# A change to a kernel

A Trainium2 kernel in raw Bass. Each change is traced through the code before it is run; then its result is given, and at the end why.

## The inputs

From the reference program:

~~~python
D_MODEL = 1024
BATCH = 1
SEQ = 1024
DEPTH = 1
DEC_BATCH = 8
DEC_SEQ = 4
PAST_LEN = 8192
PAGE_SIZE = 128
CONV_WIDTH = D_MODEL // 2
CONV_GROUPS = 4
CONV_K = 3
DN_HEADS = 4
DN_HEAD_DIM = D_MODEL // 8
DN_WIDTH = DN_HEADS * DN_HEAD_DIM
DN_CONV_K = 4
DN_CHUNK = 64
PEER_HEADS = 8
PEER_NKEYS = 128
PEER_TOPK = 16
PEER_QDIM = 128
PEER_HALF = PEER_QDIM // 2
PEER_EXPERTS = PEER_NKEYS * PEER_NKEYS
PEER_BLOCK = 256
EPS = 1e-6
SPLIT_SIZES = (CONV_WIDTH, CONV_WIDTH, CONV_WIDTH, 3 * DN_WIDTH, DN_WIDTH, DN_HEADS, DN_HEADS, 2 * D_MODEL)
IN_WIDTH = 3 * CONV_WIDTH + 4 * DN_WIDTH + 2 * DN_HEADS + 2 * D_MODEL
kernel_name = "hybrid_conv_deltanet_peer_step"
_drawn_inputs = setup_inputs
def setup_inputs(seed: int = 0) -> dict:
    key = jax.random.key(seed)
    ks = jax.random.split(key, 24)
    f32 = jnp.float32
    nrm = lambda k, shp, s: jax.random.normal(k, shp, f32) * s
    return {
        "x_prompt": nrm(ks[0], (BATCH, SEQ, D_MODEL), 1.0),
        "x_sample": nrm(ks[1], (DEC_BATCH, DEC_SEQ, D_MODEL), 1.0),
        "state_conv_a": nrm(ks[2], (DEPTH, DEC_BATCH, CONV_K - 1, CONV_WIDTH), 1.0),
        "state_conv_qkv": nrm(ks[3], (DEPTH, DEC_BATCH, DN_CONV_K - 1, 3 * DN_WIDTH), 1.0),
        "state_delta": nrm(ks[4], (DEPTH, DEC_BATCH, DN_HEADS, DN_HEAD_DIM, DN_HEAD_DIM), 0.3),
        "g_norm_mix": 1.0 + nrm(ks[5], (DEPTH, D_MODEL), 0.02),
        "w_in": nrm(ks[6], (DEPTH, D_MODEL, IN_WIDTH), D_MODEL ** -0.5),
        "w_conv_a": nrm(ks[7], (DEPTH, CONV_K, CONV_WIDTH), CONV_K ** -0.5),
        "w_conv_qkv": nrm(ks[8], (DEPTH, DN_CONV_K, 3 * DN_WIDTH), DN_CONV_K ** -0.5),
        "a_log": jnp.log(jax.random.uniform(ks[9], (DEPTH, DN_HEADS), f32, 1.0, 16.0)),
        "dt_bias": nrm(ks[10], (DEPTH, DN_HEADS), 0.1),
        "g_dn_norm": 1.0 + nrm(ks[11], (DEPTH, DN_HEAD_DIM), 0.02),
        "w_out_a": nrm(ks[12], (DEPTH, CONV_WIDTH, D_MODEL), CONV_WIDTH ** -0.5),
        "w_out_dn": nrm(ks[13], (DEPTH, DN_WIDTH, D_MODEL), DN_WIDTH ** -0.5),
        "w_o": nrm(ks[14], (DEPTH, D_MODEL, D_MODEL), D_MODEL ** -0.5),
        "g_norm_ffn": 1.0 + nrm(ks[15], (DEPTH, D_MODEL), 0.02),
        "w_query": nrm(ks[16], (DEPTH, D_MODEL, PEER_HEADS * PEER_QDIM), D_MODEL ** -0.5),
        "sub_keys": nrm(ks[17], (DEPTH, 2, PEER_HEADS, PEER_NKEYS, PEER_HALF), PEER_HALF ** -0.5),
        "expert_u": nrm(ks[18], (DEPTH, PEER_EXPERTS, D_MODEL), D_MODEL ** -0.5),
        "expert_v": nrm(ks[19], (DEPTH, PEER_EXPERTS, D_MODEL), 0.5),
        "g_norm_final": 1.0 + nrm(ks[20], (D_MODEL,), 0.02),
    }
def setup_inputs(seed=0):
    import zlib
    import numpy as np
    out = dict(_drawn_inputs(seed))
    spreads = {}
    factors = {'dt_bias': 2.712, 'g_dn_norm': 3.359, 'g_norm_final': 2.947}
    for name, (base, spread) in spreads.items():
        noise = np.random.default_rng([zlib.crc32(name.encode()), seed]).standard_normal(out[name].shape)
        drawn = base * np.exp(spread * noise) if base else spread * noise
        out[name] = __import__('jax').numpy.asarray(drawn.astype(out[name].dtype))
    for name, factor in factors.items():
        out[name] = (out[name] * factor).astype(out[name].dtype)
    return out
~~~

## The kernel

This version passes the check below. Parts that the changes do not touch are left out, as marked.

~~~python
from contextlib import ExitStack
import numpy as np
import concourse.bass as bass
from concourse import mybir
F32 = mybir.dt.float32
F32R = mybir.dt.float32r
BF16 = mybir.dt.bfloat16
F16 = mybir.dt.float16
U32 = mybir.dt.uint32
ALU = mybir.AluOpType
ACT = mybir.ActivationFunctionType
AX = mybir.AxisListType
ds = bass.ds
P = 128
D = 1024
KD = D // P
SEQ = 1024
NSEQ, SLEN = 8, 4
TS = NSEQ * SLEN
T = SEQ + TS
TH = T // 3
NT = SEQ // P
# ... lines 23 to 28 left out
NKEYS = 128
# ... lines 30 to 35 left out
GE = 4
NG = NKEYS // GE
EARLY = 2
LATE = GE - EARLY
NE = NG * EARLY
SEL_E, WM_E = 4, 2
E0 = SEL_E * (SEQ // P + 1)
GSCALE = 2.0 ** 15
WT = 48
WS = 8
# ... lines 46 to 49 left out
def constants():
# ... lines 51 to 54 left out
    def rows(x):
# ... lines 56 to 58 left out
    parts = {"ident": lo == hi, "ones": np.ones((P, P)),
# ... lines 60 to 70 left out
    parts["seqcol"] = np.tile(seq.reshape(1, -1), (P, 1))
    parts["seqrow"] = rows(seq.T)
    parts["sel"] = np.repeat(lo == np.arange(H)[None], P, axis=1)
    at, where = 0, {}
# ... lines 75 to 78 left out
CONSTANTS, CONST_AT = constants()
NCST = CONSTANTS.shape[1]
# ... lines 81 to 87 left out
def program(nc, xT, wall, small, keys, cst, histq, hista, s_in, u_blk, v_blk,
            yT, convq_out, conva_out, sp_out, ss_out, w_dram, q_dram, act_dram):
    with ExitStack() as ctx:
        def sem(name):
            return ctx.enter_context(nc.semaphore(name))
        BASE = -(-nc.sbuf_base // 64) * 64
        arena = ctx.enter_context(nc.sbuf_tensor("arena", [P, (229344 - BASE) // 4 - 8], F32))
        def at(off, name, shape, dt=F32):
            size = int(np.prod(shape[1:])) * (2 if dt in (BF16, F16) else 4)
            assert off % 4 == 0 and BASE + off + size <= 229344, (name, off, size)
            return nc.alloc_sbuf_tensor_at(name, list(shape), dt, offset=BASE + off, align_bytes=4)
        ROW = 4 * T
        XH = at(0, "XH", [P, KD, T], F32R)
        XL = at(8 * ROW, "XL", [P, KD, T], F32R)
        ring = 16 * ROW
        RAW = at(ring, "RAW", [P, 2, D])
        WH = at(ring + 8192, "WH", [P, 2, D], F32R)
        WL = at(ring + 16384, "WL", [P, 2, D], F32R)
        c0 = ring + 24576
        C = at(c0, "C", [P, NCST])
        SW = at(c0 + 4 * NCST, "SW", [P, NSMALL])
        gb_tok = at(c0 + 4 * NCST + 4 * NSMALL, "gb_tok", [P, NT + 1, 8])
        r1 = c0 + 4 * NCST + 4 * NSMALL + 288
# ... lines 111 to 116 stand in the diff
        pad = at(r1, "pad", [P, 2, PADQ])
        cy = at(r1 + 8 * PADQ, "cy", [P, 2, PADQ])
        hist = at(r1 + 16 * PADQ, "hist", [P, NQ, NSEQ, HQ])
        new_q = at(r1 + 16 * PADQ + 4 * NQ * 24, "new_q", [P, NQ, NSEQ + 1, HQ])
        ab = at(r3 + 4 * ROW, "ab", [H, 4, T])
        betaT = at(r4, "betaT", [H, T])
        sq2 = at(r1, "sq2", [P, 2, T])
        rn2 = at(r1 + 2 * ROW, "rn2", [P, 2, T])
        DN1 = at(r1, "DN1", [P, 16, 512])
        DN2 = at(r3 + 4 * ROW, "DN2", [P, 8, 512])
        S = at(r4 + ROW, "S", [P, H, P])
        SS = at(r3 + 4 * ROW, "SS", [P, NSEQ, H, P])
        kbgm = at(r1 + 12 * 2048, "kbgm", [P, H, NSEQ, TS])
        qdm = at(r1 + 14 * 2048, "qdm", [P, H, NSEQ, TS])
        gbt = at(r4 + ROW + 2112, "gbt", [P, 2, 8])
        gsc = at(r4 + ROW + 2048, "gsc", [P, 2, 4])
        ekd = at(r4 + ROW + 2080, "ekd", [P, 2, 4])
        zs = at(r1, "zs", [P, 2, T])
        on = at(r1 + 2 * ROW, "on", [P, 2, T])
# ... lines 136 to 172 left out
        gsum = small_at("gsum", [P, HP])
        iota_b = small_at("iota_b", [P, TOPK], BF16)
        dstart = small_at("dstart", [P, TOPK], BF16)
# ... lines 176 to 189 stand in the diff
        VRAW = at(r2 + 8 * ROW, "VRAW", [P, 4, GE * P])
# ... lines 191 to 197 stand in the diff
            return C[0:rows, a:a + n]
        def thirds(ap):
            return ap.rearrange("p (a b) -> p a b", a=3)
        def pset(s, rows=P):
            return PS[0:rows, 3 * s:3 * s + 3, 0:TH]
        in_c, in_x, in_w = sem("in_c"), sem("in_x"), sem("in_w")
        raw_in = [sem("raw_in0"), sem("raw_in1")]
        hi_done, lo_done, unit_done = sem("hi_done"), sem("lo_done"), sem("unit_done")
# ... lines 206 to 208 left out
        def split_hi(act, n, slot, reads, before):
            act.wait_ge(raw_in[slot], reads)
            if before is not None:
                act.wait_ge(unit_done, before)
            act.activation(WH[:, slot, :], RAW[:, slot, :], ACT.Copy).then_inc(hi_done, 1)
        def split_lo(dve, count, slot):
# ... lines 215 to 232 stand in the diff
            act.wait_ge(r["mm"], KD)
# ... lines 234 to 240 stand in the diff
                    mm = pe.matmul(PS[:, t, 0:TH], const("ones"), sq[:, k % 2, t * TH:t * TH + TH],
                                   start=k == 0, stop=k == KD - 1)
                mm.then_inc(r["mm"], 1)
        xt_done, xh_done, xl_done = sem("xt_done"), sem("xh_done"), sem("xl_done")
        def norm_act(act, base):
            for k in range(KD):
                act.wait_ge(xt_done, base + k + 1)
                act.activation(XH[:, k, :], xt[:, k % 2, :], ACT.Copy).then_inc(xh_done, 1)
        hist_in, hist_a_in, state_in = sem("hist_in"), sem("hist_a_in"), sem("state_in")
        free_q, evac_q, hist_set, conv_q, silu_q, newq_set = (sem(n) for n in (
            "free_q", "evac_q", "hist_set", "conv_q", "silu_q", "newq_set"))
        out_q, out_a, out_s = sem("out_q"), sem("out_a"), sem("out_s")
        out_y = [sem("out_y0"), sem("out_y1")]
        ab_a, ab_v, ab_p, ab_t = sem("ab_a"), sem("ab_v"), sem("ab_p"), sem("ab_t")
        l2_sq, l2_mm, l2_ln, l2_rn, l2_done = (sem(n) for n in ("l2_sq", "l2_mm", "l2_ln", "l2_rn", "l2_done"))
        zeroed = sem("zeroed")
        dn_in, dn_bc, dn_b, dn_dt, dn_eg, dn_d, dn_e, dn_f, dn_g, dn_bt, dn_x, dn_xs, dn_tt, dn_t = (sem(f"dn_{n}") for n in (
            "in", "bc", "b", "dt", "eg", "d", "e", "f", "g", "bt", "x", "xs", "tt", "t"))
        dn_ks, dn_r, dn_v, dn_vs, dn_o, dn_os, dn_ds, dn_st = (sem(f"dn_{n}") for n in (
            "ks", "r", "v", "vs", "o", "os", "ds", "st"))
        dn_m, dn_vm = sem("dn_m"), sem("dn_vm")
        free_c, silu_z, on_done, oh_h, c_hist, bc_done, bh_done, bl_done = (sem(n) for n in (
            "free_c", "silu_z", "on_done", "oh_h", "c_hist", "bc_done", "bh_done", "bl_done"))
        ol_done = sem("ol_done")
        ya_done, newa_set = sem("ya_done"), sem("newa_set")
        sig_done, y_read, m_done, mh_done, ml_done = (sem(n) for n in ("sig_done", "y_read", "m_done", "mh_done", "ml_done"))
        xr_in = [sem("xr_in0"), sem("xr_in1")]
        free_h, free_w = sem("free_h"), sem("free_w")
        keys_in, qst_in, sel_mm, sel_sc, sel_read, sel_b, sel_e, sel_g, sel_t, sel_done = (sem(f"sel_{n}") for n in (
            "keys", "q", "mm", "sc", "read", "b", "e", "g", "t", "done"))
        q_out = [sem("q_out0"), sem("q_out1")]
# ... lines 272 to 278 stand in the diff
        v_in = [sem(f"v_in{k}") for k in range(4)]
        u_hi, u_lo, u_mm, a_gelu, a_mul, a_hi, a_lo = (sem(n) for n in (
            "u_hi", "u_lo", "u_mm", "a_gelu", "a_mul", "a_hi", "a_lo"))
        v_hi, v_lo, v_mm, acc_done = (sem(n) for n in ("v_hi", "v_lo", "v_mm", "acc_done"))
        y_row = sem("y_row")
# ... lines 284 to 287 left out
        def dnh(u, k, w=P, rows=P):
            return dn(u, k)[0:rows, 0:H * w].rearrange("p (h c) -> p h c", h=H)
        def bank(b, w=P, rows=P):
            return PS[0:rows, b, 0:H * w].rearrange("p (h c) -> p h c", h=H)
# ... lines 292 to 297 stand in the diff
        LEVELS = 7
        LEVELS_S = 2
        @block.sync
        def _(sp):
            sp.dma_start(C[:, :], cst).then_inc(in_c, 16)
            sp.dma_start(SW[:, :], small).then_inc(in_w, 16)
            sp.dma_start(HID[:, :, :], xT).then_inc(in_x, 16)
            for n in range(2):
                sp.dma_start(RAW[:, n, :], wall[n]).then_inc(raw_in[n], 16)
            with sp.Fori(0, (NBLK - 3) // 2) as i:
                for r in range(2):
                    sp.wait_ge(lo_done, 2 * i + (r + 1))
                    sp.dma_start(RAW[:, r, :], wall[ds(2 * i + (r + 2), 1)].rearrange("n p c -> (n p) c")
                                 ).then_inc(raw_in[r], 16)
            sp.wait_ge(lo_done, NBLK - 2)
            sp.dma_start(RAW[:, 0, :], wall[NBLK - 1]).then_inc(raw_in[0], 16)
            for r in range(2):
                sp.sem_inc(e_out[r], 16)
            for r in range(2):
                sp.wait_ge(lo_done, NBLK - r)
                sp.dma_start(RAW[:, r, :], u_blk[r]).then_inc(e_in[r], 16)
            with sp.Fori(0, NE // 2 - 1) as i:
                for r in range(2):
# ... lines 321 to 333 stand in the diff
            sp.dma_start(GW[:, :, :], w_dram[0]).then_inc(gw_in, 16)
            for r in range(2):
                sp.wait_ge(e_out[r], 16 * (NE // 2 + 1))
            for r in range(2):
                sp.dma_start(AS[:, r, :], act_dram[r]).then_inc(as_in[r], 16)
            with sp.Fori(0, NG - 1) as i:
                for r in range(2):
                    sp.wait_ge(u_lo, 2 * i + (r + 1))
                    sp.dma_start(RAW[:, r, :], u_blk[ds(2 * i + (NE + 2 + r), 1)].rearrange("n p c -> (n p) c")
                                 ).then_inc(u_in[r], 16)
                for r in range(2):
                    sp.wait_ge(s_lo, 2 * i + (r + 1))
                    sp.dma_start(AS[:, r, :], act_dram[ds(2 * i + (2 + r), 1)].rearrange("n p c -> (n p) c")
                                 ).then_inc(as_in[r], 16)
                sp.wait_ge(a_mul, 2 * i + 2)
# ... lines 349 to 356 left out
        def _(pool):
# ... lines 358 to 398 left out
            for j in range(KD):
                if j >= 2:
                    pool.wait_ge(free_h, j + 1)
                pool.dma_start(xr[:, j % 2, :], xT[:, j, :]).then_inc(xr_in[j % 2], 16)
            pool.wait_ge(xl_done, 2 * KD)
            pool.dma_start(KEYS[:, :, :], keys).then_inc(keys_in, 16)
            pool.iota(iota_b[:, :], pattern=[[1, TOPK]], base=0, channel_multiplier=0,
# ... lines 406 to 411 left out
            pool.dma_start(qst[:, :, :], q_dram[:, :, 0:P]).then_inc(qst_in, 16)
            with pool.Fori(0, NT - 1) as i:
                pool.wait_ge(sel_mm, i + 1)
# ... lines 415 to 421 stand in the diff
                pool.wait_ge(w_out[b], 16 * (NWB // 2 + 1))
            for s in range(4):
                pool.dma_start(VRAW[:, s, :], v_blk[s]).then_inc(v_in[s], 16)
            with pool.Fori(0, 2 * NG - 1) as i:
                for s in range(4):
                    pool.wait_ge(v_lo, 4 * i + (s + 1))
                    pool.dma_start(VRAW[:, s, :], v_blk[ds(4 * i + (4 + s), 1)].rearrange("n p c -> (n p) c")
                                   ).then_inc(v_in[s], 16)
            pool.wait_ge(out_a, 16)
# ... lines 431 to 437 stand in the diff
            act.drain().then_inc(silu_q, 2)
            with act.Fori(0, NQ // 2) as i:
                for r in range(2):
                    split_hi(act, None, 1 - r, 16 * i + (16 + 16 * r), 2 * i + (r + 1))
                    act.wait_ge(newq_set, 2 * i + (r + 1))
                    act.wait_ge(unit_done, 2 * i + (r + 2))
                    act.activation(pad[:, r, HQ:HQ + 2 * TH].rearrange("p (a b) -> p a b", a=2),
                                   PS[:, 3 * r:3 * r + 2, 0:TH], ACT.Copy)
                    act.activation(pad[:, r, HQ + 2 * TH:HQ + SEQ], PS[:, 3 * r + 2, 0:SEQ - 2 * TH], ACT.Copy)
                    act.activation(
                        pad[:, r, HQ + SEQ:PADQ].rearrange("p (s c) -> p s c", s=NSEQ)[:, :, HQ:HQ + SLEN],
                        PS[:, 3 * r + 2, SEQ - 2 * TH:TH].rearrange("p (s c) -> p s c", s=NSEQ), ACT.Copy
# ... lines 450 to 490 left out
            def dn_scaled(u, n, w):
                act.wait_ge(dn_e, n)
                for h in range(H):
                    act.activation(dnh(u, VB, P, w)[:, h, :], PS[0:w, 3 * u, h * P:h * P + P], ACT.Copy,
                                   scale=gbt[0:w, u, H + h:H + h + 1])
                    ins = act.activation(dnh(u, KDEC, P, w)[:, h, :], PS[0:w, 6 + u, h * P:h * P + P], ACT.Copy,
# ... lines 497 to 547 left out
            with act.Fori(0, KD // 2) as i:
                for q in range(2):
                    for r in range(3):
# ... lines 551 to 553 left out
                        if r < 2:
                            if r == 0:
                                act.wait_ge(m_done, 2 * i + (q + 1))
                            act.wait_ge(unit_done, 8 * i + filled(B_Y + 4 * q + r))
                            act.activation(thirds(sig[:, r, :]), pset(1 - r), ACT.Sigmoid).then_inc(sig_done, 1)
            act.wait_ge(m_done, KD + 1)
            act.wait_ge(unit_done, filled(unit_of(B_O - 1)))
            for k in range(KD):
                act.activation(XH[:, k, :], HID[:, k, :], ACT.Copy).then_inc(mh_done, 1)
            with act.Fori(0, KD // 2) as i:
                for r in range(2):
# ... lines 565 to 572 stand in the diff
                n = B_WQ + j
                if n + 1 < NBLK:
                    split_hi(act, n + 1, (n + 1) % 2, 16 * ((n + 1) // 2 + 1), filled(unit_of(n - 1)))
                if j >= 2:
                    act.wait_ge(q_out[j % 2], 16 * (j // 2))
                act.wait_ge(unit_done, filled(unit_of(n)))
                act.activation(thirds(qrow[:, j % 2, :]), pset(n % 2), ACT.Copy).then_inc(free_w, 1)
            def e_split(slot, used, reads):
                act.wait_ge(e_in[slot], reads)
                act.wait_ge(e_mm, used)
                act.activation(WH[:, slot, :], RAW[:, slot, :], ACT.Copy).then_inc(e_hi, 1)
            def e_block(n, slot, reads, more=True):
                if more:
# ... lines 586 to 596 stand in the diff
            sel_scores()
            def sel_act(i, last):
                for r in range(SEL_E):
                    e_block(SEL_E * i + r, r % 2, 16 * (SEL_E // 2) * i + 16 * (r // 2 + 1))
                    if r == 0 and not last:
# ... lines 602 to 610 left out
            act.drain().then_inc(w_evac, 2)
# ... lines 612 to 642 left out
            def group_act(g, last):
                act.wait_ge(v_mm, 8 * g + 2)
                for e in range(EARLY):
                    act.wait_ge(s_mul, 2 * g + (e + 1))
                    act.activation(AH[:, e, :], AS[:, e, :], ACT.Copy).then_inc(s_hi, 1)
                for d in range(2):
                    v_split(d, 32 * g + 16, 8 * g + (d + 1))
                for c in range(LATE):
                    act.wait_ge(u_mm, 2 * g + (c + 1))
                    act.activation(thirds(AF[:, EARLY + c, :]), pset(c), ACT.Gelu).then_inc(a_gelu, 1)
                    if c == 0 and not last:
                        u_split(0, 16 * g + 32, 2 * g + 1)
                    act.wait_ge(a_mul, 2 * g + (c + 1))
                    act.activation(AH[:, EARLY + c, :], AF[:, EARLY + c, :], ACT.Copy).then_inc(a_hi, 1)
                if not last:
                    u_split(1, 16 * g + 32, 2 * g + 2)
                for d in range(2, 8):
                    v_split(d, 32 * g + 16 * (d // 4 + 1), 8 * g + (d + 1))
# ... lines 661 to 680 stand in the diff
            pe.wait_ge(ab_v, 1)
            for t in range(NT + 1):
                w = P if t < NT else TS
                for k, src in enumerate((ab[:, 3, :], betaT[:, :])):
                    mm = pe.matmul(PS[0:w, 6, 8 * t + H * k:8 * t + H * k + H], src[:, t * P:t * P + w],
                                   C[0:H, 0:H], start=True, stop=True)
            mm.then_inc(ab_p, 1)
            def norms(first, last):
                for c in range(first, last):
# ... lines 690 to 692 left out
                    for t in range(3):
                        mm = pe.matmul(PS[:, 3 * (c % 2) + t, 0:TH], const("ones"),
                                       sq2[:, c % 2, t * TH:t * TH + TH], start=True, stop=True)
                    mm.then_inc(l2_mm, 1)
            norms(0, 2 * H)
            def mm4(out, lhs, rhs, start=True, stop=True):
                for h in range(H):
                    ins = pe.matmul(out(h), lhs(h), rhs(h), start=start, stop=stop)
# ... lines 701 to 733 left out
            with pe.Fori(0, NPAIR) as i:
# ... lines 735 to 743 left out
                for u in range(2):
# ... lines 745 to 749 left out
                    for h in range(H):
                        pe.matmul(bank(3 * u)[:, h, :], S[:, h, :], dnh(u, QD)[:, h, :], start=True, stop=False)
                        mm = pe.matmul(bank(3 * u)[:, h, :], dnh(u, VN)[:, h, :], dnh(u, QKT)[:, h, :], start=False, stop=True)
# ... lines 753 to 761 left out
            for h in range(H):
                for s in range(NSEQ):
                    mm = pe.matmul(PS[0:TS, 6, h * P:h * P + P], kbgm[:, h, s, :], SS[:, s, h, :],
# ... lines 765 to 770 left out
            for h in range(H):
                for s in range(NSEQ):
                    pe.matmul(bank(0, TS)[:, h, :], SS[:, s, h, :], qdm[:, h, s, :], start=s == 0, stop=False)
                mm = pe.matmul(bank(0, TS)[:, h, :], dnh(0, VN, P, TS)[:, h, :], dnh(0, QKT, TS, TS)[:, h, :],
# ... lines 775 to 786 left out
            with pe.Fori(0, (B_Y - B_Z) // 2) as i:
                for r in range(2):
                    pe.wait_ge(lo_done, 2 * i + (B_Z + r + 1))
                    pe.wait_ge(free_c, 2 * i + (r + 1))
                    products(pe, 1 - r, 1 - r, XH, XL).then_inc(unit_done, 1)
            pe.wait_ge(ol_done, H)
            pe.wait_ge(bl_done, H)
            with pe.Fori(0, KD // 2) as i:
                for q in range(2):
                    for r in range(2):
                        pe.wait_ge(lo_done, 6 * i + (B_Y + 3 * q + r + 1))
                        pe.wait_ge(y_read, 4 * i + (2 * q + r + 1))
                        products(pe, (1 + q + r) % 2, 1 - r, XH, XL).then_inc(unit_done, 1)
                    pe.wait_ge(lo_done, 6 * i + (B_Y + 3 * q + 3))
                    pe.wait_ge(sig_done, 4 * i + (2 * q + 1))
# ... lines 802 to 842 stand in the diff
            pe.drain().then_inc(e_mm, 2)
            sel_scores(0)
# ... lines 845 to 854 stand in the diff
                    pe.wait_ge(w_evac, 12 * i + (s + 1))
                    for t in range(WS):
                        for k in range(2):
                            mm = pe.matmul(PS[:, 2 * (s % 2) + t // 4, (t % 4) * P:(t % 4) * P + P],
# ... lines 859 to 896 stand in the diff
                dve.wait_ge(r["rn"], 1)
                def low(k):
                    dve.wait_ge(xh_done, base + k + 1)
                    dve.tensor_tensor(XL[:, k, :], xt[:, k % 2, :], XH[:, k, :].bitcast(F32),
                                      ALU.subtract).then_inc(xl_done, 1)
                for k in range(KD):
                    if k >= 2:
                        dve.drain()
                    dve.scalar_tensor_tensor(out=xt[:, k % 2, :], in0=src[:, k, :],
                                             scalar=SW[:, col + k:col + k + 1], in1=rn[:, :],
                                             op0=ALU.mult, op1=ALU.mult).then_inc(xt_done, 1)
# ... lines 908 to 911 left out
            norm(HID, rms_sems["na"], S_MIX, 0)
# ... lines 913 to 915 left out
            LQ = PADQ - HQ
            with dve.Fori(0, NQ // 2) as i:
                for r in range(2):
# ... lines 919 to 922 left out
                    for t in range(HQ + 1):
# ... lines 924 to 926 left out
                        else:
                            dve.drain()
                            ins = dve.scalar_tensor_tensor(out=cy[:, r, 0:LQ], in0=pad[:, r, t:t + LQ], scalar=weight,
# ... lines 930 to 951 left out
            def dn_diff(u, n, w, sfx):
# ... lines 953 to 956 left out
                for h in range(H):
                    ins = dve.scalar_tensor_tensor(
# ... lines 959 to 989 left out
            with dve.Fori(0, NPAIR) as i:
# ... lines 991 to 1002 left out
                for u in range(2):
                    dn_residual(u, 2 * i + (u + 1), P, 2 * i + 2)
                    dve.wait_ge(dn_ds, 2 * i + (u + 1))
                    for h in range(H):
                        ins = dve.scalar_tensor_tensor(out=S[:, h, :], in0=S[:, h, :], scalar=dnh(u, EXPG)[:, h, P - 1:P],
# ... lines 1008 to 1015 left out
            for src, dst in ((KBG, kbgm), (QD, qdm)):
                for h in range(H):
                    ins = dve.tensor_tensor(dst[:, h, :, :], dnh(0, src, TS)[:, h, :].unsqueeze(1).broadcast_to([P, NSEQ, TS]),
# ... lines 1019 to 1025 left out
            for s in range(NSEQ + 1):
# ... lines 1027 to 1031 left out
                if s >= 1:
                    dve.wait_ge(dn_ds, NT + s)
                    for h in range(H):
                        last = SLEN * s - 1
                        ins = dve.scalar_tensor_tensor(
# ... lines 1037 to 1050 left out
            LA = PADA - HA
            for i in range(H):
# ... lines 1053 to 1072 left out
                for t in range(HA + 1):
# ... lines 1074 to 1077 left out
                    else:
                        ins = dve.scalar_tensor_tensor(out=ya[:, 0:LA], in0=pada[:, t:t + LA], scalar=weight,
# ... lines 1080 to 1094 left out
            with dve.Fori(0, KD // 2) as i:
                for q in range(2):
                    row = thirds(HID[:, ds(2 * i + q, 1), :].rearrange("p n t -> p (n t)"))
# ... lines 1098 to 1120 left out
            norm(HID, rms_sems["nb"], S_FFN, KD)
# ... lines 1122 to 1126 left out
            def sel_dve(i, cols):
# ... lines 1128 to 1178 left out
                def each(x):
                    return x.unsqueeze(3).broadcast_to([w, HP, TOPK, TOPK])
                def row(x):
                    return x.unsqueeze(1).unsqueeze(1).broadcast_to([w, HP, TOPK, TOPK])
# ... lines 1183 to 1195 left out
                dve.tensor_tensor(r(hot), each(r(topf)), row(const("iota16", w)), ALU.is_equal)
                dve.drain()
                dve.tensor_tensor(r(pick), r(hot), over(f2[:, :, 1, :]), ALU.mult)
# ... lines 1199 to 1202 left out
                dve.drain()
                dve.reciprocal(r(gsum), r(gsum))
                dve.drain()
# ... lines 1206 to 1221 stand in the diff
            dve.drain()
            sel_dve(NT, slice(T - P, T))
            dve.drain()
            dve.wait_ge(iota_set, 2)
            with dve.Fori(0, NWB // 2) as i:
                for s in range(2 * WT // WS):
                    cols = ds(2 * WT * i + WS * s, WS)
# ... lines 1229 to 1241 stand in the diff
            for n in range(E0 + WM_E * (NWB // 2) + 1, NE):
                e_low(n, n % 2)
            def u_low(m, slot):
                dve.wait_ge(u_hi, m)
                dve.tensor_tensor(WL[:, slot, :], RAW[:, slot, :], WH[:, slot, :].bitcast(F32), ALU.subtract).then_inc(u_lo, 1)
            def s_gated(g, e):
# ... lines 1248 to 1250 left out
                dve.tensor_tensor(AS[:, e, :], AS[:, e, :], GW[:, :, e], ALU.mult).then_inc(s_mul, 1)
            def v_low(d, s):
                dve.wait_ge(v_hi, s)
                dve.tensor_tensor(VL[:, d % 2, :], VRAW[:, d % 4, :], VH[:, d % 2, :].bitcast(F32), ALU.subtract).then_inc(v_lo, 1)
            dve.drain().then_inc(acc_done, 2)
# ... lines 1256 to 1296 left out
def kernel(x_prompt, x_sample, state_conv_a, state_conv_qkv, state_delta, g_norm_mix, w_in, w_conv_a,
# ... lines 1298 to 1301 left out
    def chunks(w, *tail):
# ... lines 1303 to 1306 left out
    at = {}
# ... lines 1308 to 1310 left out
        at[name] = w[:, o:o + n]
# ... lines 1312 to 1339 left out
    order = np.concatenate([second[:, :EARLY].ravel(), second[:, EARLY:].ravel()])
# ... lines 1341 to 1357 left out
    ins = [nc.dram_tensor(n, a.shape, F32, kind="ExternalInput").ap() for n, a in arrays.items()]
# ... lines 1359 to 1369 left out
~~~

## The check

Each version is built for the chip and then run in the instruction-level simulator with its race detector on. The run must end, and the outputs must be finite and agree with the reference within bounds. A version can fail by a data race, a semaphore race, a deadlock, NaN or inf, wrong values, a read of memory that it has not written, or a refusal by the build. The simulator fills memory that was never written with NaN and refuses most reads of bytes that still belong to an earlier tile.

## Change 1, to the kernel above

~~~diff
--- before.py
+++ after.py
@@ -111,6 +111,7 @@
         r2, r3, r4 = r1 + 8 * ROW, r1 + 16 * ROW, r1 + 24 * ROW
         HID = at(r1, "HID", [P, KD, T])
         sq = at(r3, "sq", [P, 2, T])
+        sqb = at(r2, "sqb", [P, 2, T])
         rn = at(r3 + 2 * ROW, "rn", [P, T])
         xt = at(r3 + 3 * ROW, "xt", [P, 2, T])
         QKV = at(r2, "QKV", [P, NQ, T])
@@ -176,14 +177,17 @@
         tick = small_at("tick", [P, 1])
         stg = at(r2, "stg", [P, 2, NG, WT, GE])
         oh0 = r2 + 2 * 512 * WT
-        assert o[0] <= oh0 + 8192
         IOTA = at(oh0, "IOTA", [P, NKEYS, WS], F16)
         HOT1 = at(oh0 + 2048, "HOT1", [P, 2, NKEYS, WS], F16)
-        HOT2 = at(oh0 + 6144, "HOT2", [P, NKEYS, WS], F16)
-        EG = at(oh0 + 8192, "EG", [P, 4, T], F16)
+        HOT2 = at(oh0 + 6144, "HOT2", [P, 2, NKEYS, WS], F16)
+        HOTG = at(oh0 + 10240, "HOTG", [P, 2, 2, NKEYS, WS], F16)
+        as0 = oh0 + 10240 + 8192 + 64
+        assert o[0] <= as0
+        AS = at(as0, "AS", [P, EARLY, T])
+        sqc = at(as0, "sqc", [P, 2, T])
         late = CONST_AT["upto"][0]
-        assert 4 * (NCST - late) >= 8192
-        HOTG = at(c0 + 4 * late, "HOTG", [P, 2, 2, NKEYS, WS], F16)
+        assert 4 * (NCST - late) >= 8 * T
+        EG = at(c0 + 4 * late, "EG", [P, 4, T], F16)
         AH = at(r2, "AH", [P, GE, T], F32R)
         AL = at(r2 + 4 * ROW, "AL", [P, GE, T], F32R)
         AF = at(r2 + 4 * ROW, "AF", [P, GE, T])
@@ -191,7 +195,7 @@
         VH = at(r2 + 8 * ROW + 8192, "VH", [P, 2, GE * P], F32R)
         VL = at(r2 + 8 * ROW + 12288, "VL", [P, 2, GE * P], F32R)
         GW = at(r2 + 8 * ROW + 16384, "GW", [P, T, GE])
-        AS = at(r2 + 12 * ROW + 16384, "AS", [P, EARLY, T])
+        assert r2 + 12 * ROW + 16384 <= as0
         PS = ctx.enter_context(nc.psum_tensor("PS", [P, 8, 512], F32))
         def const(name, rows=P):
             a, n = CONST_AT[name]
@@ -215,18 +219,21 @@
             dve.wait_ge(hi_done, count)
             dve.tensor_tensor(WL[:, slot, :], RAW[:, slot, :], WH[:, slot, :].bitcast(F32),
                               ALU.subtract).then_inc(lo_done, 1)
-        def products(pe, slot, s, xh, xl, chunks=range(KD), base=0, bank=None, part=slice(None)):
-            first = 3 * s if bank is None else bank
+        def products(pe, slot, s, xh, xl, chunks=range(KD), base=0, ready=None):
             steps = [(k, n, t) for k in chunks for n in range(3) for t in range(3)]
-            for k, n, t in steps[part]:
+            for k, n, t in steps:
+                if ready is not None and n == 0 and t == 0:
+                    pe.wait_ge(ready[0], ready[1] + k + 1)
                 w, x = ((WH, xh), (WH, xl), (WL, xh))[n]
-                mm = pe.matmul(PS[:, first + t, 0:TH], w[:, slot, k * P:k * P + P],
+                mm = pe.matmul(PS[:, 3 * s + t, 0:TH], w[:, slot, k * P:k * P + P],
                                x[:, k - base, t * TH:t * TH + TH],
                                start=(k == chunks[0] and n == 0), stop=(k == chunks[-1] and n == 2))
             return mm
         rms_sems = {n: {k: sem(f"{n}_{k}") for k in ("sq", "mm", "rn", "ln")} for n in ("na", "nb", "nc")}
-        def rms_act(act, src, r):
+        def rms_act(act, src, r, sq, rows=None):
             for k in range(KD):
+                if rows is not None:
+                    act.wait_ge(rows[0], rows[1] + k)
                 if k >= 2:
                     act.wait_ge(r["mm"], k - 1)
                 act.activation(sq[:, k % 2, :], src[:, k, :], ACT.Square).then_inc(r["sq"], 1)
@@ -234,7 +241,7 @@
             act.activation(thirds(rn[:, :]), pset(0), ACT.Ln, scale=1.0 / D, bias=EPS).then_inc(r["ln"], 1)
             act.wait_ge(r["ln"], 1)
             act.activation(rn[:, :], rn[:, :], ACT.Exp, scale=-0.5).then_inc(r["rn"], 1)
-        def rms_pe(pe, r):
+        def rms_pe(pe, r, sq):
             for k in range(KD):
                 pe.wait_ge(r["sq"], k + 1)
                 for t in range(3):
@@ -272,7 +279,7 @@
         e_in, e_out = [sem("e_in0"), sem("e_in1")], [sem("e_out0"), sem("e_out1")]
         e_hi, e_lo, e_mm, e_gelu = (sem(n) for n in ("e_hi", "e_lo", "e_mm", "e_gelu"))
         iota_set = sem("iota_set")
-        w_hot, w_mm, w_evac = sem("w_hot"), sem("w_mm"), sem("w_evac")
+        w_second, w_hot, w_mm, w_evac = sem("w_second"), sem("w_hot"), sem("w_mm"), sem("w_evac")
         w_out = [sem("w_out0"), sem("w_out1")]
         u_in, gw_in, as_in = [sem("u_in0"), sem("u_in1")], sem("gw_in"), [sem("as_in0"), sem("as_in1")]
         s_mul, s_hi, s_lo = sem("s_mul"), sem("s_hi"), sem("s_lo")
@@ -292,6 +299,8 @@
         def seqs(buf, base, k, first, n):
             return buf[:, base:base + NSEQ * (SLEN + k)].rearrange(
                 "p (s c) -> p s c", s=NSEQ)[:, :, first:first + n]
+        def e_bank(slot, t):
+            return PS[:, (6 + slot, 4, 5)[t], 0:TH]
         KST, VST, GBC, DIFF, DT, EXPG, KB, KBG, QD, MT, QKT, KDEC = range(12)
         X, VN, TM, BT, RES, TTR, VB = VST, VST, GBC, DIFF, DIFF, DT, KB
         NPAIR = NT // 2
@@ -321,13 +330,13 @@
                     sp.wait_ge(e_lo, 2 * i + (r + 1))
                     sp.dma_start(RAW[:, r, :], u_blk[ds(2 * i + (r + 2), 1)].rearrange("n p c -> (n p) c")
                                  ).then_inc(e_in[r], 16)
-                    sp.wait_ge(e_gelu, 2 * i + (r + 2))
+                    sp.wait_ge(e_gelu, 6 * i + (3 * r + 6))
                     sp.dma_start(act_dram[ds(2 * i + r, 1)].rearrange("n p c -> (n p) c"), AS[:, r, :]
                                  ).then_inc(e_out[r], 16)
             for r in range(2):
                 sp.wait_ge(e_lo, NE - 1 + r)
                 sp.dma_start(RAW[:, r, :], u_blk[NE + r]).then_inc(u_in[r], 16)
-                sp.wait_ge(e_gelu, NE + r)
+                sp.wait_ge(e_gelu, 3 * (NE + r))
                 sp.dma_start(act_dram[NE - 2 + r], AS[:, r, :]).then_inc(e_out[r], 16)
             for b in range(2):
                 sp.wait_ge(w_out[b], 16 * (NWB // 2 + 1))
@@ -415,7 +424,7 @@
                 pool.dma_start(qst[:, :, :], q_dram[:, :, ds(P * i + P, P)]).then_inc(qst_in, 16)
             pool.wait_ge(sel_mm, NT)
             pool.dma_start(qst[:, :, :], q_dram[:, :, T - P:T]).then_inc(qst_in, 16)
-            pool.wait_ge(sel_done, NT + 1)
+            pool.wait_ge(sel_done, NT + 2)
             pool.iota(IOTA[:, :, :], pattern=[[1, NKEYS], [0, WS]], base=0, channel_multiplier=0,
                       allow_small_or_imprecise_dtypes=True).then_inc(iota_set, 1)
             for b in range(2):
@@ -431,7 +440,7 @@
         @block.scalar
         def _(act):
             act.wait_ge(in_x, 16)
-            rms_act(act, HID, rms_sems["na"])
+            rms_act(act, HID, rms_sems["na"], sq)
             norm_act(act, 0)
             split_hi(act, 0, 0, 16, None)
             act.drain().then_inc(free_q, 2)
@@ -565,8 +574,7 @@
                     nxt = B_O + r + 1
                     split_hi(act, None, nxt % 2, 16 * i + 16 * (nxt // 2 + 1),
                              2 * i + filled(unit_of(B_O) + r - 1))
-            act.wait_ge(free_h, KD + 2)
-            rms_act(act, HID, rms_sems["nb"])
+            rms_act(act, HID, rms_sems["nb"], sqb, (free_h, 3))
             norm_act(act, KD)
             act.drain().then_inc(free_w, 2)
             for j in range(HP):
@@ -586,11 +594,12 @@
                     e_split(1 - slot, n + 2, reads + 16 * slot)
                 act.wait_ge(e_out[slot], reads)
                 act.wait_ge(e_mm, n + 3)
-                act.activation(thirds(AS[:, slot, :]), PS[:, 5:8, 0:TH], ACT.Gelu).then_inc(e_gelu, 1)
+                for t in (1, 2, 0):
+                    act.activation(AS[:, slot, t * TH:t * TH + TH], e_bank(slot, t), ACT.Gelu).then_inc(e_gelu, 1)
             def sel_scores():
                 act.activation(sc[:, :, :].rearrange("p (b n) k -> p b (n k)", b=4), PS[:, 0:4, :],
                                ACT.Copy).then_inc(sel_sc, 1)
-            act.drain().then_inc(e_gelu, 1)
+            act.drain().then_inc(e_gelu, 3)
             act.wait_ge(unit_done, filled(unit_of(NBLK - 1)))
             e_split(0, 2, 16)
             act.wait_ge(sel_mm, 1)
@@ -661,20 +670,18 @@
             with act.Fori(0, NG - 1) as g:
                 group_act(g, False)
             group_act(NG - 1, True)
-            act.wait_ge(acc_done, 8 * NG + 2)
-            rms_act(act, HID, rms_sems["nc"])
+            rms_act(act, HID, rms_sems["nc"], sqc, (acc_done, 8 * (NG - 1) + 3))
         @block.tensor
         def _(pe):
             pe.drain().then_inc(unit_done, 1)
             pe.wait_ge(in_c, 16)
-            rms_pe(pe, rms_sems["na"])
-            pe.wait_ge(xl_done, KD)
+            rms_pe(pe, rms_sems["na"], sq)
             pe.wait_ge(rms_sems["na"]["rn"], 1)
             with pe.Fori(0, NQ // 2) as i:
                 for r in range(2):
                     pe.wait_ge(lo_done, 2 * i + (r + 1))
                     pe.wait_ge(free_q, 2 * i + (r + 1))
-                    products(pe, r, r, XH, XL).then_inc(unit_done, 1)
+                    products(pe, r, r, XH, XL, ready=(xl_done, 0) if r == 0 else None).then_inc(unit_done, 1)
             pe.wait_ge(lo_done, B_AB + 1)
             pe.wait_ge(free_q, B_AB + 1)
             products(pe, 0, 0, XH, XL).then_inc(unit_done, 1)
@@ -802,41 +809,51 @@
                     products(pe, (1 + q) % 2, 1, BH, BL, range(0, H)).then_inc(unit_done, 1)
                     pe.wait_ge(sig_done, 4 * i + (2 * q + 2))
                     products(pe, (1 + q) % 2, 0, OH, OL, range(H, KD), H).then_inc(unit_done, 1)
-            pe.wait_ge(ml_done, KD)
             with pe.Fori(0, KD // 2) as i:
                 for r in range(2):
                     pe.wait_ge(lo_done, 2 * i + (B_O + r + 1))
                     pe.wait_ge(free_h, 2 * i + (r + 1))
-                    products(pe, 1 - r, 1 - r, XH, XL).then_inc(unit_done, 1)
-            rms_pe(pe, rms_sems["nb"])
-            pe.wait_ge(xl_done, 2 * KD)
+                    products(pe, 1 - r, 1 - r, XH, XL, ready=(ml_done, 0) if r == 0 else None).then_inc(unit_done, 1)
+            pe.wait_ge(free_h, KD + 2)
+            rms_pe(pe, rms_sems["nb"], sqb)
+            pe.wait_ge(rms_sems["nb"]["rn"], 1)
             with pe.Fori(0, HP // 2) as i:
                 for r in range(2):
                     pe.wait_ge(lo_done, 2 * i + (B_WQ + r + 1))
                     pe.wait_ge(free_w, 2 * i + (r + 1))
-                    products(pe, 1 - r, 1 - r, XH, XL).then_inc(unit_done, 1)
+                    products(pe, 1 - r, 1 - r, XH, XL, ready=(xl_done, KD) if r == 0 else None).then_inc(unit_done, 1)
             def sel_scores(n):
                 pe.wait_ge(qst_in, 16 * n + 16)
                 for h in range(HP):
                     mm = pe.matmul(PS[:, h // 2, (h % 2) * 256:(h % 2) * 256 + 256], qst[:, h, :],
                                    KEYS[:, h, :], start=True, stop=True)
                 mm.then_inc(sel_mm, 1)
-            def e_block(n, slot, part=slice(None)):
-                if not part.start:
-                    pe.wait_ge(e_lo, n + 1)
-                    pe.wait_ge(e_gelu, n + 1)
-                mm = products(pe, slot, 0, XH, XL, bank=5, part=part)
-                if part.stop is None:
+            STEPS = [(0, p, t) for t in range(3) for p in range(3)] + [
+                (k, p, t) for k in range(1, KD) for p in range(3) for t in range(3)]
+            def e_block(n, slot, first=0, last=len(STEPS)):
+                for at_step in range(first, last):
+                    k, p, t = STEPS[at_step]
+                    if at_step == 0:
+                        pe.wait_ge(e_lo, n + 1)
+                    if k == 0 and p == 0 and t > 0:
+                        pe.wait_ge(e_gelu, 3 * n + t)
+                    w, x = ((WH, XH), (WH, XL), (WL, XH))[p]
+                    mm = pe.matmul(e_bank(slot, t), w[:, slot, k * P:k * P + P], x[:, k, t * TH:t * TH + TH],
+                                   start=(k == 0 and p == 0), stop=(k == KD - 1 and p == 2))
+                if last == len(STEPS):
                     mm.then_inc(e_mm, 1)
             def sel_pe(i, last):
                 for r in range(SEL_E):
                     e_block(SEL_E * i + r, r % 2)
                     if r == 0 and not last:
                         pe.wait_ge(sel_sc, i + 1)
+                        pe.wait_ge(sel_done, i + 1)
                         sel_scores(i + 1)
+                if not last:
+                    pe.wait_ge(sel_sc, i + 2)
                 pe.wait_ge(sel_g, i + 1)
                 for k, x in enumerate((e1, e2, gate)):
-                    mm = pe.matmul(PS[:, 4, k * P:k * P + P], x[:, :], const("ident"), start=True, stop=True)
+                    mm = pe.matmul(PS[:, 0, k * P:k * P + P], x[:, :], const("ident"), start=True, stop=True)
                 mm.then_inc(sel_t, 1)
             pe.wait_ge(keys_in, 16)
             pe.wait_ge(free_w, HP + 2)
@@ -845,10 +862,10 @@
             with pe.Fori(0, NT) as i:
                 sel_pe(i, False)
             sel_pe(NT, True)
-            pe.wait_ge(sel_done, NT + 1)
+            pe.wait_ge(sel_done, NT + 2)
             pe.drain().then_inc(w_mm, 2)
             parts = 2 * WT // WS
-            each = KD * 9 * WM_E // parts
+            each = len(STEPS) * WM_E // parts
             with pe.Fori(0, NWB // 2) as i:
                 for s in range(parts):
                     pe.wait_ge(w_hot, 12 * i + (s + 1))
@@ -859,38 +876,40 @@
                                            HOT1[:, s % 2, :, t], HOTG[:, s % 2, k, :, t], start=k == 0, stop=k == 1)
                     mm.then_inc(w_mm, 1)
                     e, v = divmod(s, parts // WM_E)
-                    stop = None if v == parts // WM_E - 1 else each * (v + 1)
-                    e_block(WM_E * i + (E0 + e), e, slice(each * v, stop))
+                    e_block(WM_E * i + (E0 + e), e, each * v, each * (v + 1))
             for n in range(E0 + WM_E * (NWB // 2), NE):
                 e_block(n, n % 2)
-            pe.wait_ge(e_gelu, NE + 1)
+            pe.wait_ge(e_gelu, 3 * NE + 3)
             pe.drain().then_inc(v_mm, 2)
             def group_pe(g):
                 for c in range(LATE):
                     pe.wait_ge(u_lo, 2 * g + (c + 1))
                     pe.wait_ge(acc_done, 8 * g + (c + 1))
                     products(pe, c, c, XH, XL).then_inc(u_mm, 1)
-                for d in range(8):
-                    pe.wait_ge(v_lo, 8 * g + (d + 1))
-                    if d < 2:
-                        pe.wait_ge(a_gelu, 2 * g + (d + 1))
-                    else:
-                        pe.wait_ge(acc_done, 8 * g + (d + 1))
-                    for c in range(GE):
-                        if d == 0 and c == 0:
-                            pe.wait_ge(s_lo, 2 * g + EARLY)
-                        if d == 0 and c >= EARLY:
-                            pe.wait_ge(a_lo, 2 * g + (c - EARLY + 1))
-                        for n, (w, x) in enumerate(((VH, AH), (VH, AL), (VL, AH))):
-                            for t in range(3):
-                                mm = pe.matmul(PS[:, 3 * (d % 2) + t, 0:TH], w[:, d % 2, c * P:c * P + P],
-                                               x[:, c, t * TH:t * TH + TH],
-                                               start=(c == 0 and n == 0), stop=(c == GE - 1 and n == 2))
-                    mm.then_inc(v_mm, 1)
+                order = [(d, c) for cs in (range(GE - 1), (GE - 1,)) for d in range(2) for c in cs]
+                order += [(d, c) for d in range(2, 8) for c in range(GE)]
+                for d, c in order:
+                    if c == 0:
+                        pe.wait_ge(v_lo, 8 * g + (d + 1))
+                        if d < 2:
+                            pe.wait_ge(a_gelu, 2 * g + (d + 1))
+                        else:
+                            pe.wait_ge(acc_done, 8 * g + (d + 1))
+                    if d == 0 and c == 0:
+                        pe.wait_ge(s_lo, 2 * g + EARLY)
+                    if d == 0 and c >= EARLY:
+                        pe.wait_ge(a_lo, 2 * g + (c - EARLY + 1))
+                    for n, (w, x) in enumerate(((VH, AH), (VH, AL), (VL, AH))):
+                        for t in range(3):
+                            mm = pe.matmul(PS[:, 3 * (d % 2) + t, 0:TH], w[:, d % 2, c * P:c * P + P],
+                                           x[:, c, t * TH:t * TH + TH],
+                                           start=(c == 0 and n == 0), stop=(c == GE - 1 and n == 2))
+                    if c == GE - 1:
+                        mm.then_inc(v_mm, 1)
             with pe.Fori(0, NG) as g:
                 group_pe(g)
-            pe.wait_ge(acc_done, 8 * NG + 2)
-            rms_pe(pe, rms_sems["nc"])
+            pe.wait_ge(acc_done, 8 * NG + 1)
+            rms_pe(pe, rms_sems["nc"], sqc)
         @block.vector
         def _(dve):
             def norm(src, r, col, base):
@@ -1206,16 +1225,17 @@
                 dve.tensor_tensor(g3, g3, r(gsum).unsqueeze(2).broadcast_to([w, HP, TOPK]), ALU.mult).then_inc(sel_g, 1)
                 e_low(SEL_E * i + 4, 0)
                 dve.wait_ge(sel_t, n)
-                dve.tensor_copy(EG[:, 0, cols], PS[:, 4, 0:w])
-                dve.tensor_copy(EG[:, 1, cols], PS[:, 4, P:P + w])
-                dve.tensor_scalar(EG[:, 2, cols], PS[:, 4, 2 * P:2 * P + w], GSCALE, None, ALU.mult)
-                dve.drain()
-                dve.scalar_tensor_tensor(out=EG[:, 3, cols], in0=PS[:, 4, 2 * P:2 * P + w], scalar=GSCALE,
+                dve.tensor_copy(EG[:, 0, cols], PS[:, 0, 0:w])
+                dve.tensor_copy(EG[:, 1, cols], PS[:, 0, P:P + w])
+                dve.tensor_scalar(EG[:, 2, cols], PS[:, 0, 2 * P:2 * P + w], GSCALE, None, ALU.mult)
+                dve.drain()
+                dve.scalar_tensor_tensor(out=EG[:, 3, cols], in0=PS[:, 0, 2 * P:2 * P + w], scalar=GSCALE,
                                          in1=EG[:, 2, cols], op0=ALU.mult, op1=ALU.subtract).then_inc(sel_done, 1)
             dve.wait_ge(iota_set, 1)
             dve.tensor_tensor(dstart[:, 1:TOPK], const("start16")[:, 1:TOPK], const("start16")[:, 0:TOPK - 1], ALU.subtract)
             dve.tensor_copy(dstart[:, 0:1], const("start16")[:, 0:1])
             e_low(0, 0)
+            dve.drain().then_inc(sel_done, 1)
             with dve.Fori(0, NT) as i:
                 dve.drain()
                 sel_dve(i, ds(P * i, P))
@@ -1229,13 +1249,12 @@
                     def row(k):
                         return EG[:, k, cols].unsqueeze(1).broadcast_to([P, NKEYS, WS])
                     dve.wait_ge(w_mm, 12 * i + (s + 1))
+                    dve.tensor_tensor(HOT2[:, s % 2], IOTA[:, :, :], row(1), ALU.is_equal).then_inc(w_second, 1)
                     dve.tensor_tensor(HOT1[:, s % 2], IOTA[:, :, :], row(0), ALU.is_equal)
-                    dve.tensor_tensor(HOT2[:, :, :], IOTA[:, :, :], row(1), ALU.is_equal)
-                    dve.drain()
+                    dve.wait_ge(w_second, 12 * i + (s + 1))
                     for k in range(2):
-                        ins = dve.tensor_tensor(HOTG[:, s % 2, k], HOT2[:, :, :], row(2 + k), ALU.mult)
+                        ins = dve.tensor_tensor(HOTG[:, s % 2, k], HOT2[:, s % 2], row(2 + k), ALU.mult)
                     ins.then_inc(w_hot, 1)
-                    dve.drain()
                     if s % 6 == 3:
                         e = s // 6
                         e_low(WM_E * i + (E0 + 1 + e), 1 - e)
~~~

### Trace

1. Hunks in order.
   - Names and layout: `sqb` (r2); `HOT2` doubled; `HOTG` moved to oh0+10240; `AS` and `sqc` at `as0`; `EG` moved over the late constants.
   - `products` gains `ready`. `rms_act` and `rms_pe` take `sq`, and `rms_act` also `rows`.
   - `w_second` and `e_bank` are new.
   - sync: `e_gelu` thresholds are tripled. pool: `sel_done` threshold is NT+2.
   - scalar: nb and nc squares start per row; gelu is three activations; the seed is 3.
   - tensor: waits are per chunk; `STEPS` and a new `e_block`; transposes go to bank 0; the `group_pe` order changes.
   - vector: bank 0 reads, a `sel_done` seed, and hot tiles without drains.

2. Layout in bytes, with ROW = 4·1056 = 4224.
   - `stg` is 2·32·48·4·4 = 49152, so oh0 = r2+49152. IOTA takes 2048, HOT1 4096, HOT2 4096, HOTG 8192, ending at r2+67584.
   - as0 = r2+67648. GW ends at r2+50688+16384 = 67072, so the new assert holds.
   - AS ends at r2+76096, against 75520 before, a growth of 576 bytes. The arena total needs NCST and NSMALL, which are not printed, so it cannot be formed.
   - The smalls ended by oh0+8192 under the old assert, so `o[0] <= as0` holds.

3. Does the hot region overlap live data? IOTA, HOT1 and HOT2 may lie on the smalls, but IOTA waits `sel_done, NT + 2` (seed 1 plus NT+1 trips), and DVE writes hot tiles after `iota_set` 2. GW overlaps IOTA, HOT1, HOT2 and HOTG, and VL overlaps IOTA. The GW load waits `w_out`, which follows evacuation, matmul and `w_hot`, so every hot read is over.

4. EG over constants from `upto` on: EG is written during selection, while `iota16` is still read by each `sel_dve`; `ident` comes first in `parts`. The positions of `iota16` and `start16` are in left-out lines, as is the column count for the new assert `>= 8 * T` (8448, previously 8192). Neither can be decided here. `ones` stands second, so nc still has it.

5. `e_bank`: slot 0 uses banks 6, 4, 5 and slot 1 uses 7, 4, 5. Gelu order is t = 1, 2, 0, seed 3.
   - Block n, t=1 waits 3n+1: 3+3(n-1)+1, the first gelu of block n-1. For n=1 it is 4. t=2 waits 3n+2. Both are exact.
   - t=0 has no gelu wait. Bank 6+slot was last read by block n-2's third gelu, at count 3n, while block n-1 only demanded 3n-1. Is that a race? Block n waits `e_lo, n + 1`. That needs `e_hi` of block n, whose `e_split` Act issues inside `e_block(n-1)` or, in the w loop, before it, after all gelus of n-2. The Trainium skill's engine page states ScalarE is strict FIFO, so the read has ended. Closed.
   - sync: block 2i+r finishes at 3+3(2i+r)+3 = 6i+3r+6, matching. Tail: 3(NE-2+r)+6 = 3(NE+r). PE's `3 * NE + 3` is all blocks.

6. Parts in the w loop: len(STEPS) = 72, each = 72·2/12 = 12; s=0 runs steps 0 to 11, s=5 runs 60 to 71 and increments `e_mm`. All gelu waits fall in steps 0 to 8. The w matmuls use banks 0 to 3, disjoint from 4 to 7.

7. Bank 0 transposes. Trip i: scores i+1 wait `sel_done, i + 1`, i.e. DVE finished reading trip i-1's transposes (seed 1 plus i). For i=0 the seed suffices, and DVE issues it before its loop. Transposes wait `sel_sc, i + 2`, so Act has copied scores i+1. On the last trip that wait was already passed at i=NT-1.
   Can this cycle? Act's copy of scores i+1 follows gelu 4i and the PE scores; of the printed waits, DVE trip i-1 needs only `sel_t` of trip i-1 and `e_low` 4i, whose split Act issues in block 4i-1. PE needs nothing later. No cycle. Part of Act's handoff is left out.

8. Hot tiles: s=0: `HOT2[:, s % 2]` increments `w_second` to 1; DVE waits `12 * i + (s + 1)`, so HOTG reads finished data. HOT1 has no drain, yet `w_hot` sits on the second HOTG product, later in the same strict FIFO queue. Next trip, s=1, uses the other HOT2 half; s=2 reuses half 0 after HOTG of s=0, which its `w_mm` wait covers. HOT1 and HOTG reuse is held by `w_mm, 12 * i + (s + 1)`. `e_low` writes only WL. For i=1, s=0 the count is 13, with 12 already given. One incrementer, exact waits.

9. nb norm. `free_h` seed 2, so row k is ready at k+3; `(free_h, 3)` fits. PE's squares sum in pset(0) waits KD+2, all evacuated. The first WQ product waits `rn`, so the Ln read is over. `sqb` on r2 starts while later W_O rows still use `xr`; the address of `xr` is left out. Y-stage operands there are dead, since the first `free_h` past the seed needs a finished W_O unit.
   Chunk waits: XL chunk k follows XH chunk k. For W_O, `ml_done` follows Act's `m_done, KD + 1`, so the Y PSUM reads are finished; unit 0 ends only after all eight chunks, so HID rows are not overwritten early. For na, `rn` covers pset(0).

10. nc: row k of the last group is accumulated at 8(NG-1)+3+k; k=7 gives 8NG+2. PE waits 8NG+1, row 6, which last read banks 0 to 2; row 7 uses 3 to 5. `sqc` on AS: accumulation of d=0 followed `s_lo`, so AS reads are over.

11. `group_pe`: order (0,0..2), (1,0..2), (0,3), (1,3). d=0 and d=1 use banks 0-2 and 3-5, so each `start` clears only its own banks. d=1 waits `a_gelu, 2g+2`, so the gelu read of pset(1) is done. `a_lo` 2g+1 precedes c=2 and 2g+2 precedes c=3. `v_mm` rises d=0 then d=1. Act splits d=0 and d=1 before the gelus (`v_mm` 8g+2 already met). Would DVE compute `v_low(1)` before needing `v_mm` of d=0? The DVE loop is left out; nothing printed makes it wait.

12. Weighing: every printed count, bank and order closes. The riskiest new access is the unguarded t=0 write into bank 6+slot, closed by `pe.wait_ge(e_lo, n + 1)`. Residual doubt lies in unprinted places: constants under EG, `xr`, the DVE group loop and the arena total. The forecast is a pass.

Verdict before the run: it passes the check (chance of passing: 77 in 100).

### Result

The version passed the check.

## Why change 1 passed

A near version failed with a data race:

~~~text
RaceCondition: Single-core race (core 0)
WRITE(AS_122) without proper synchronization with prior op READ(AS_122) that updates e_out0 to 528, but this WRITE only waited on e_out0 >= 512. The prior op is SDMA packets on HWDGE queue of SP (qSPDynamicHW) engines 0,1,2,3,4,5,6,7,8,9,10,11,12,13,14,15 (#199 on engine 0).
Prior Instruction I-223 :  SP DMACopy wait:S[e_gelu]>=189 out=[dt.float32@activations_set+8380416:[[1056, 128], [1, 1056]]] in=[dt.float32@AS_122_set:[[2112, 128], [1, 1056]]] queue=qSPDynamicHW mode=Copy oob_is_err=True cce_op=AluOpType.bypass single_packet=False ant_dge_precooked=True  update:S[e_out0]+=16
[cut]
~~~

From that version to this one:

~~~diff
--- before.py
+++ after.py
@@ -337,5 +337,5 @@
                 sp.wait_ge(e_lo, NE - 1 + r)
                 sp.dma_start(RAW[:, r, :], u_blk[NE + r]).then_inc(u_in[r], 16)
-                sp.wait_ge(e_gelu, 3 * (NE - 1 + r))
+                sp.wait_ge(e_gelu, 3 * (NE + r))
                 sp.dma_start(act_dram[NE - 2 + r], AS[:, r, :]).then_inc(e_out[r], 16)
             for b in range(2):
~~~

The seed of 3 and three gelu increments per block put block n's end at `e_gelu` 3 + 3(n+1) = 3n + 6. The tail stores blocks NE-2+r, so it must wait 3(NE-2+r) + 6, which is `sp.wait_ge(e_gelu, 3 * (NE + r))`. With NE = 64 and r = 0 that is 192, the third gelu of block 62.

The near version waits `3 * (NE - 1 + r)`, 189: that ensures only block 61 is finished. The message shows `wait:S[e_gelu]>=189` on the store from AS that raises `e_out0` to 528. The part printed names the tensor written, AS, but not the writing instruction. Likely it is block 62's gelu into AS slot 0: Act's `act.wait_ge(e_out[slot], reads)` would there be 16·(62/2 + 1) = 512, the printed figure. Nothing then orders store and gelu. At 192 all three gelus precede the store.

The counting rule comes from the code; the race from the message. In the kernel before the change one gelu per block, from a seed of 1, gave `e_gelu, NE + r`. On a chip the early store could send stale bytes to `act_dram` (not run).

The trace in hindsight. The forecast was right. Step 5 decided it: "Tail: 3(NE-2+r)+6 = 3(NE+r)" is the very line the near version gets wrong. Steps 4, 9 and 11 rested on left-out lines (constants under EG, the address of `xr`, the DVE group loop), as did the arena total in step 2, and step 7's claim that DVE trip i-1 "needs only `sel_t`" rests partly on unprinted `sel_dve` lines. The pass settles these for the simulator. Step 12 ranked the t=0 write into bank 6+slot as riskiest; the passing run reported nothing there.

To carry over. When one increment per block becomes several and the seed changes, recompute every waiter's threshold, the unrolled tail after the loop included, from the count at which the last piece it needs finishes.
